# A change to a kernel

A Trainium2 kernel in raw Bass. Each change is traced through the code before it is run; then its result is given, and at the end why.

## The inputs

From the reference program:

~~~python
D_MODEL = 1024
BATCH = 1
SEQ = 512
DEPTH = 1
S5_GROUPS = 16
S5_GROUP_DIM = 16
S5_WIDTH = S5_GROUPS * S5_GROUP_DIM
S5_STATE = 64
S5_DT_MIN = 1e-3
S5_DT_MAX = 1e-1
MLSTM_HEADS = 4
MLSTM_HEAD_DIM = 96
MLSTM_WIDTH = MLSTM_HEADS * MLSTM_HEAD_DIM
MLSTM_CHUNK = 128
CONV_WIDTH = 4
FOX_HEADS = 6
FOX_HEAD_DIM = 64
FOX_WIDTH = FOX_HEADS * FOX_HEAD_DIM
FOX_BLOCK = 128
N_BRANCHES = 3
FFN_HIDDEN = -(-8 * D_MODEL // (3 * 256)) * 256
EPS = 1e-6
IN_SIZES = (S5_WIDTH,
            MLSTM_WIDTH,
            MLSTM_WIDTH,
            MLSTM_WIDTH,
            MLSTM_HEADS,
            MLSTM_HEADS,
            FOX_WIDTH,
            FOX_WIDTH,
            FOX_WIDTH,
            FOX_HEADS,
            N_BRANCHES * D_MODEL)
N_IN = S5_WIDTH + 3 * MLSTM_WIDTH + 2 * MLSTM_HEADS + 3 * FOX_WIDTH + FOX_HEADS + N_BRANCHES * D_MODEL
kernel_name = 'hybrid_s5_mlstm_fox_adaln'
~~~

The reference program's inputs, by name, type and shape:

~~~text
x: float32 [1, 512, 1024]
c: float32 [1, 1024]
mod_w: float32 [1, 1024, 6144]
mod_b: float32 [1, 6144]
norm1_g: float32 [1, 1024]
norm2_g: float32 [1, 1024]
w_in: float32 [1, 1024, 5646]
b_in: float32 [1, 5646]
s5_a_re: float32 [1, 16, 64]
s5_a_im: float32 [1, 16, 64]
s5_log_dt: float32 [1, 16]
s5_b_re: float32 [1, 16, 64, 16]
s5_b_im: float32 [1, 16, 64, 16]
s5_c_re: float32 [1, 16, 16, 64]
s5_c_im: float32 [1, 16, 16, 64]
s5_d: float32 [1, 256]
s5_w_glu: float32 [1, 256, 256]
mlstm_conv_w: float32 [1, 4, 384]
mlstm_conv_b: float32 [1, 384]
mlstm_wq: float32 [1, 4, 96, 96]
mlstm_wk: float32 [1, 4, 96, 96]
mlstm_norm_g: float32 [1, 384]
w_up_s5: float32 [1, 256, 1024]
w_up_mlstm: float32 [1, 384, 1024]
w_up_fox: float32 [1, 384, 1024]
w_out: float32 [1, 1024, 1024]
ffn_w1: float32 [1, 1024, 2816]
ffn_w3: float32 [1, 1024, 2816]
ffn_w2: float32 [1, 2816, 1024]
final_g: float32 [1024]
~~~

## The kernel

This version passes the check below. Parts that the changes do not touch are left out, as marked.

~~~python
import math
from contextlib import ExitStack
import concourse.bass as bass
from concourse import mybir
F32 = mybir.dt.float32
F32R = mybir.dt.float32r
I32 = mybir.dt.int32
ALU = mybir.AluOpType
ACT = mybir.ActivationFunctionType
AX = mybir.AxisListType
P = 128
D = 1024
KB = D // P
L = 512
# ... lines 15 to 18 left out
S5W, GD, NST = 256, 16, 64
NS5 = S5W // GD * NST // P
MH, MD = 4, 96
MW = MH * MD
FH, FD = 6, 64
# ... lines 24 to 38 left out
A_CHUNKS = ([("u", i) for i in range(2)] + [("mqk", i) for i in range(3)] + [("f", 0)]
# ... lines 40 to 58 left out
def build(nc, x, c, mod_w, mod_b, norm1_g, norm2_g, w_in, b_in, a_re, a_im, log_dt, b_re, b_im,
# ... lines 60 to 62 left out
    with es:
        base = (nc.sbuf_base + 127) // 128 * 128
        KiB = 1024
        def at(name, shape, dt, kib):
            return nc.alloc_sbuf_tensor_at(name, shape, dt, offset=base + int(kib * KiB))
        def sem(name):
            return es.enter_context(nc.semaphore(name))
# ... lines 70 to 79 left out
        ones = sm("ones", [P])
# ... lines 81 to 92 left out
        bq8 = sm("bq8", [3])
# ... lines 94 to 99 left out
        sel = sm("sel", [10], F32R)
# ... lines 101 to 104 left out
        emt = sm("emt", [NT, MH])
        mden = sm("mden", [2, NT])
        mrms = sm("mrms", [NT * MH])
        nmx = sm("nmx", [2])
        rsum = sm("rsum", [NT * FH])
        rinv = sm("rinv", [NT * FH])
# ... lines 111 to 133 left out
        pb = at("pb", [P, 2, L], F32, 111)
        xnT = at("xnT", [P, KB, L], F32, 99)
        hs = at("hs", [P, 2, L], F32, 121)
# ... lines 137 to 149 stand in the diff
        ctmp = at("ctmp", [P, L], F32, X + 11.5)
        tpos = at("tpos", [P, P], F32, X + 11.5)
        bT = at("bT", [P, 2, NS5, P], F32, X + 13.5)
        qr = at("qr", [MD, 2, L], F32, X + 13.5)
        kr = at("kr", [MD, 2, L], F32, X + 17.5)
        bpad = at("bpad", [P, 2, NS5, 4, 2, GD], F32, X + 21.5)
        pf = at("pf", [P, 2, L], F32, X + 21.5)
        pt = at("pt", [P, 2, L], F32, X + 25.5)
# ... lines 158 to 167 stand in the diff
        modB = at("modB", [P, 4, 2 * D], F32, Z)
        fcum = at("fcum", [10, L], F32, Z + 36.125)
        rows1 = at("rows1", [P, P], F32, Z + 36.125)
        rows2 = at("rows2", [P, P], F32, Z + 36.625)
        negm = at("negm", [MH, L], F32, Z + 38.125)
        bsrc = at("bsrc", [P, 2, NS5, GD], F32, Z + 38.125)
        bbar = at("bbar", [P, 2, NS5, GD], F32, Z + 39.125)
        nft = at("nft", [42, 2, L], F32R, Z + 40.125)
        negr = at("negr", [36, L], F32R, Z + 42.125)
        bx = at("bx", [P, 2, NS5, GD], F32, Z + 40.125)
        by = at("by", [P, 2, NS5, GD], F32, Z + 41.125)
        dy = at("dy", [P, 2, NS5, 32], F32, Z + 40.125)
        dx = at("dx", [P, 2, NS5, 32], F32, Z + 44.125)
        cdup = at("cdup", [P, 2, 2, 2, NST], F32, Z + 42.125)
        fo = at("fo", [P, FW], F32, Z + 44.125)
# ... lines 183 to 193 stand in the diff
                at("macc2", [P, D], F32, X + 21.5), at("macc3", [P, D], F32, 107)]
# ... lines 195 to 201 stand in the diff
        htm2 = at("htm2", [P, 4, L], F32, 131)
        whi4 = at("whi4", [P, 4, KB, P], F32R, 55)
        a_hi = at("a_hi", [P, NF, L], F32R, 71)
# ... lines 205 to 221 left out
        s_small = sem("small_weights_loaded")
# ... lines 223 to 247 left out
        s_xt = sem("x_transposed")
        s_xnc = sem("x_transposed_copied")
        s_hhi = sem("h_hi_ready")
# ... lines 251 to 256 stand in the diff
        s_tab = sem("s5_tables")
        s_bpad = sem("s5_b_placed")
        s_bt = sem("s5_b_transposed")
# ... lines 260 to 285 left out
        s_cx = sem("conv_silu")
        s_vt = sem("v_transposed")
        s_vc = sem("v_copied")
        s_pad = sem("padding_zeroed")
        s_mqk = sem("mlstm_qk_product")
# ... lines 291 to 304 left out
        s_fs = sem("fox_scores")
# ... lines 306 to 353 left out
        row = 0
# ... lines 355 to 370 left out
        PE_COLS = ((1280, 1792), (1792, 2048))
# ... lines 372 to 376 left out
        MQK_AT = [18 + 3 * h for h in range(MH)]
# ... lines 378 to 388 left out
        def _(sp_):
# ... lines 390 to 395 left out
            for k in range(KB):
                sp_.dma_start((modA, modB)[k // 4][:, k % 4], mod_w[k * P:(k + 1) * P, 0:2 * D]
                              ).then_inc(s_mod0[k], 16)
                if k == 1:
                    for src, n, r in ROWS1[5:]:
                        sp_.dma_start(rows1[r:r + n, :], src).then_inc(s_rows1, 16)
            for s in range(3):
                sp_.dma_start(raw[:, s], win_cols(*A_CHUNKS[s])).then_inc(w_loaded[s], 16)
            sp_.dma_start(bsrc[:, 0], b_re.rearrange("(i g) n p -> (g n) i p", g=2)).then_inc(s_s5w, 16)
            sp_.dma_start(bsrc[:, 1], b_im.rearrange("(i g) n p -> (g n) i p", g=2)).then_inc(s_s5w, 16)
            for q, src in enumerate((c_re, c_im)):
                for dup in range(2):
                    sp_.dma_start(cdup[:, q, :, dup, :], src.rearrange("(i g) p n -> (g p) i n", g=8)
                                  ).then_inc(s_s5w, 16)
            sp_.wait_ge(s_zero, 2)
            for c0, n, at0 in ((OFF_MF, MH, 0), (OFF_FF, FH, MH), (OFF_MI, MH, 32)):
# ... lines 412 to 418 stand in the diff
                    sp_.dma_start(wqk[p0:p1, 6 * q + e, :], src[h, d0:d0 + p1 - p0, :]).then_inc(s_small, 16)
            for s in range(4, NA):
                sp_.wait_ge(w_mm, s - 3)
                if s == S_F:
                    for c0, n, at0 in ((OFF_MF, MH, 0), (OFF_FF, FH, MH), (OFF_MI, MH, 32)):
# ... lines 424 to 426 left out
                else:
                    sp_.dma_start(raw[:, s % 4], win_cols(*A_CHUNKS[s])).then_inc(w_loaded[s % 4], 16)
                if s == 8:
                    sp_.wait_ge(s_evac, A_CHUNKS.index(("u", 1)) + 1)
                    for j in range(4):
# ... lines 432 to 437 stand in the diff
                        for b in range(4):
                            sp_.dma_start(y5[32 * b:32 * b + 32, :, j, :],
# ... lines 440 to 462 left out
            sp_.dma_start(gfin[:], final_g.rearrange("(a n) -> a n", a=1).broadcast_to([P, D])).then_inc(s_gf, 16)
# ... lines 464 to 486 left out
        def _(pool):
# ... lines 488 to 490 left out
            nc.gpsimd.memset(ones[:], 1.0).then_inc(s_const, 1)
# ... lines 492 to 498 left out
            nc.gpsimd.memset(wqk[:], 0.0).then_inc(s_pad, 1)
# ... lines 500 to 502 left out
            def link(ins):
                steps[0] += 1
                ins.then_inc(pool_step, 1)
                pool.wait_ge(pool_step, steps[0])
# ... lines 507 to 516 left out
            def decay():
# ... lines 518 to 520 left out
                ts(c_(PK), c_(PK), MAGIC, None, ALU.subtract)
# ... lines 522 to 535 left out
                T(c_(M4), c_(M4), c_(M4), ALU.mult).then_inc(s_mag, 1)
            pool.wait_ge(s_t3, 1)
            decay()
# ... lines 539 to 545 stand in the diff
                    dst = pm[:, PJ[j]:PJ[j] + P]
                    nc.gpsimd.affine_select(out=dst, in_=dst, compare_op=ALU.is_ge, fill=0.0, base=0,
                                            pattern=[[1, P]], channel_multiplier=-1).then_inc(s_mk, 1)
# ... lines 549 to 557 left out
            for k in H2_POOL:
                pool.wait_ge(s_hf, k + 1)
                T(h_lo[:, k], htm2[:, k % 4], h_hi[:, k].bitcast(F32), ALU.subtract).then_inc(s_hlop, 1)
# ... lines 561 to 569 left out
        def _(act):
            steps = [0]
            def link(ins):
                steps[0] += 1
                ins.then_inc(act_step, 1)
                act.wait_ge(act_step, steps[0])
# ... lines 576 to 579 left out
            act.dma_start(rows2[104:112, :].rearrange("i (j n) -> i j n", n=32),
                          s5_d.rearrange("(i n) -> i n", n=32).unsqueeze(1).broadcast_to([NS5, 4, 32])
                          ).then_inc(s_rows, 16)
            for src, n, r in ROWS1[:5]:
                act.dma_start(rows1[r:r + n, :], src).then_inc(s_rows1, 16)
# ... lines 585 to 592 left out
            A(rstd[:], ssq[:], ACT.Sqrt, bias=epst[:, 0:1], scale=1.0 / D).then_inc(s_std, 1)
            act.wait_ge(s_scal, 1)
            A(sp[:, SN], sp[:, TH], ACT.Sin).then_inc(s_trig, 1)
            A(sp[:, SH], sp[:, TH], ACT.Sin, scale=0.5).then_inc(s_trig, 1)
            def tables():
                act.wait_ge(s_ang, NS5)
                A(tab_s[:], tab_c[:], ACT.Sin, scale=TURN).then_inc(s_tab, 1)
                link(A(tab_c[:], tab_c[:], ACT.Abs))
                A(tab_c[:], tab_c[:], ACT.Sin, bias=halfpi[:, 0:1], scale=-TURN).then_inc(s_tab, 1)
            def hi(s):
# ... lines 603 to 605 left out
                if s == S_F:
                    A(w_high(s)[:, :, 0:10], raw[:, s % 4, :, 0:10], ACT.Copy)
                    A(w_high(s)[:, :, 32:36], raw[:, s % 4, :, 32:36], ACT.Copy).then_inc(w_hi, 1)
                else:
                    A(w_high(s), raw[:, s % 4], ACT.Copy).then_inc(w_hi, 1)
            def evac(s):
                kind, i = A_CHUNKS[s]
# ... lines 613 to 619 stand in the diff
                b = vec[:, vb:vb + 1]
                if kind == "u":
                    A(uj[:, i], src[:].rearrange("p (c j) -> p j c", j=4), ACT.Identity, bias=b).then_inc(s_evac, 1)
                elif kind in ("mqk", "fk"):
                    dst = {"mqk": mqk, "fk": kf}[kind]
                    A(dst[:, i], src[:], ACT.Identity, bias=b).then_inc(s_evac, 1)
                elif kind in ("mv", "fv"):
                    v = i + 3 * (kind == "fv")
                    if v >= 2:
                        act.wait_ge(s_vt, v - 1)
                    A(vtmp[:, v % 2], src[:], ACT.Identity, bias=b).then_inc(s_evac, 1)
                elif kind == "mo":
# ... lines 632 to 642 stand in the diff
                    if i == 12:
                        act.wait_ge(s_slabd, 4 * KB)
                    if i == 20:
# ... lines 646 to 648 left out
                    A(gates[:, i], src[:], ACT.Tanh, bias=hb[:, i:i + 1], scale=0.5).then_inc(s_evac, 1)
            def v_copy(v):
                act.wait_ge(s_vt, v + 1)
                src = ps[6][:].rearrange("p (t n) -> p t n", n=P)
                if v >= 3:
                    A(vf[:, :, (v - 3) * P:(v - 2) * P], src, ACT.Copy).then_inc(s_vc, 1)
                    return
                if v == 0:
                    act.wait_ge(s_mod1, 2)
                cuts = sorted({v * P, (v + 1) * P} | {m for m in range(0, MW, MD) if v * P < m < (v + 1) * P})
                for c0, c1 in zip(cuts, cuts[1:]):
# ... lines 660 to 665 stand in the diff
                if n >= 2:
                    act.wait_ge(s_fv, n - 1)
                A(pt[:, n % 2, 0:P * (t + 1)], ps[5][:, 0:P * (t + 1)], ACT.Copy).then_inc(s_fc, 1)
            def fox_exp(n):
                t, h = divmod(n, FH)
# ... lines 671 to 675 left out
                ln = P * (t + 1)
                A(pf[:, n % 2, 0:ln], ps[3 + n % 2][:, 0:ln], ACT.Exp, bias=nmx[:, n % 2:n % 2 + 1],
                  accum_out=rsum[:, n:n + 1]).then_inc(s_fe, 1)
            def fox_hi(t):
                act.wait_ge(s_foc, t + 1)
                A(yf_hi[:, :, t * P:(t + 1) * P], fox[:, :, t * P:(t + 1) * P], ACT.Copy).then_inc(s_yhi, 1)
            def row_copy(n):
                act.wait_ge(s_mrow, n + 1)
                ln = PE_COLS[n][1] - PE_COLS[n][0]
                A(modrow[:, n, 0:ln], ps[4 + n][0:1, 0:ln], ACT.Copy).then_inc(s_mrowc, 1)
            for k in range(KB):
                act.wait_ge(s_xt, k + 1)
                A(xnT[:, k], ps[k % 4][:], ACT.Copy).then_inc(s_xnc, 1)
# ... lines 689 to 692 left out
            for k in range(KB):
                act.wait_ge(s_modc, 2 + 2 * (k // 4))
                b, g = modc[:, k:k + 1], gs1[:, k:k + 1]
                if k % 2:
                    if k >= 3:
                        act.wait_ge(s_hlo, k - 1)
                    A(hs[:, 1], xnT[:, k], ACT.Identity, bias=b, scale=g).then_inc(s_hs, 1)
                A(h_hi[:, k], xnT[:, k], ACT.Identity, bias=b, scale=g).then_inc(s_hhi, 1)
            hi(2)
            hi(3)
            for t in range(1, S_F1):
# ... lines 704 to 711 left out
                if t == B_AT + 3:
                    act.wait_ge(s_bt, 4)
                    for g in range(4):
                        q, ut = divmod(g, 2)
                        A(bT[:, q, 4 * ut:4 * ut + 4, :].rearrange("p a b -> p (a b)"), ps[BT_BANK[g]][:],
                          ACT.Copy).then_inc(s_btc, 1)
                    blocks = bpad[:].rearrange("n q i j g p -> n (q i) j (g p)")
                    A(blocks[:, :, 0:3], blocks[:, :, 3:4].broadcast_to([P, 16, 3, 32]), ACT.Copy).then_inc(s_brep, 1)
                for ut in range(2):
                    if t == KM_AT[ut] + 3:
# ... lines 722 to 724 left out
                        for j in range(4):
                            ins = A(hkr[32 * j:32 * j + 32, 4 * ut:4 * ut + 4, 32 * j:P],
                                    lag[32 * j:32 * j + 32, :, 0:P - 32 * j], ACT.Copy)
                        ins.then_inc(s_kc, 1)
                if t == 16:
                    link(A(lf[:], fz[0:10, :], ACT.Abs))
                    link(A(lf[:], lf[:], ACT.Exp, scale=-1.0))
                    A(lf[:], lf[:], ACT.Ln, bias=1.0).then_inc(s_ln, 1)
# ... lines 733 to 735 left out
                if t in (10, 12, 14):
                    ci = (t - 10) // 2
                    act.wait_ge(s_conv, ci + 1)
                    if ci:
                        act.wait_ge(s_cx, ci)
                    A(ctmp[:], cx[:, ci], ACT.Tanh, scale=0.5).then_inc(s_convt, 1)
# ... lines 742 to 746 left out
                for h in range(MH):
                    a = MQK_AT[h]
                    if t == a + 3:
                        act.wait_ge(s_mqk, h + 1)
# ... lines 751 to 754 left out
                        A(qr[:, h % 2, :], ps[2][0:MD, :], ACT.Copy, scale=0.5).then_inc(s_mqkc, 1)
                        A(kr[:, h % 2, :], ps[5][0:MD, :], ACT.Copy, scale=0.5 * MD ** -0.5).then_inc(s_mqkc, 1)
# ... lines 757 to 761 left out
                for i in range(2):
                    if t == 33 + 2 * i:
                        act.wait_ge(s_glu, i + 1)
                        act.wait_ge(s_ymm, 2)
                        A(pb[:, i], ps[(2, 7)[i]][:], ACT.Tanh, scale=0.5).then_inc(s_glut, 1)
                if t == 36:
                    act.wait_ge(s_mvar, 1)
                    A(mrms[:], mrms[:], ACT.Sqrt, bias=epst[:, 0:1], scale=1.0 / MD).then_inc(s_mstd, 1)
                if t == 38:
                    act.wait_ge(s_y5, 2)
                    act.wait_ge(s_ms, NT * MH)
                    for i in range(2):
                        A(ys_hi[:, i].rearrange("p (c j) -> p j c", j=4), y5[:, i], ACT.Copy,
                          scale=0.5).then_inc(s_yhi, 1)
                if t == 42:
# ... lines 777 to 782 stand in the diff
                if 0 <= p < 12:
                    fox_exp(2 * p)
                if 0 <= p - 1 < 12:
# ... lines 786 to 795 left out
                if 0 <= n < KB:
                    act.wait_ge(s_x2t, n + 1)
                    A(xT[:, n], ps[6][:], ACT.Copy).then_inc(s_x2c, 1)
                n = t - S_UP - 3
                if 0 <= n < KB:
                    for m in ([n - 1] if n else []) + ([n] if n == KB - 1 else []):
                        act.wait_ge(s_sum, 2 * (m + 1))
                        A(m_hi[:, m], mt[m % 2][:, 0], ACT.Copy, scale=0.5).then_inc(s_mhi, 1)
# ... lines 804 to 809 left out
            def scaled(n):
                A(x1g[:, n], xT[:, n], ACT.Copy, scale=gs2[:, n:n + 1]).then_inc(s_x1g, 1)
# ... lines 812 to 816 left out
            for n in range(S_F1 - 3 - S_OUT, KB):
                if n == KB - 1:
                    act.wait_ge(w_mm, S_F1 - 1)
                    for s in range(S_F1, S_F1 + 2):
                        act.wait_ge(w_loaded[s % 4], SLOT_LOADS[s])
                        A(whi4[:, s % 4], raw[:, s % 4], ACT.Copy).then_inc(w_hi, 1)
# ... lines 823 to 827 left out
            A(rstd[:], ps[5][:, 0:NT], ACT.Sqrt, bias=epst[:, 0:1], scale=1.0 / D).then_inc(s_std, 1)
            act.wait_ge(w_loaded[(S_F1 + 2) % 4], SLOT_LOADS[S_F1 + 2])
            A(whi4[:, (S_F1 + 2) % 4], raw[:, (S_F1 + 2) % 4], ACT.Copy).then_inc(w_hi, 1)
            for k in range(KB):
# ... lines 832 to 835 left out
                A(h_hi[:, k], htmp[:, k % 4], ACT.Identity, bias=b).then_inc(s_hf, 1)
# ... lines 837 to 839 left out
            A(whi4[:, s % 4], raw[:, s % 4], ACT.Copy).then_inc(w_hi, 1)
            def silu_pair(i, u):
# ... lines 842 to 845 left out
                A(a_hi[:, bass.ds(n, 1), :].rearrange("p a b -> p (a b)"), aa[:, u], ACT.Copy).then_inc(s_ahi, 1)
            with act.Fori(0, NF // 2 - 1) as i:
                for u in range(2):
                    silu_pair(i, u)
                    for w in range(2):
# ... lines 851 to 853 left out
                        A(whi4[:, s % 4], raw[:, s % 4], ACT.Copy).then_inc(w_hi, 1)
            def hi_w2(q):
# ... lines 856 to 859 left out
                A(whi4[:, s % 4, 0:nk], raw[:, s % 4, 0:nk], ACT.Copy).then_inc(w_hi, 1)
# ... lines 861 to 865 left out
            for n in (NF - 2, NF - 1):
# ... lines 867 to 870 left out
                A(a_hi[:, n], aa[:, u], ACT.Copy).then_inc(s_ahi, 1)
# ... lines 872 to 882 left out
            A(rstd[:], ps[6][:, 8:8 + NT], ACT.Sqrt, bias=epst[:, 0:1], scale=1.0 / D).then_inc(s_std, 1)
            for t in range(NT):
                act.wait_ge(s_std, 4)
                act.wait_ge(s_og, t + 1)
                A(otok[:, t, 0:512], otok[:, t, 0:512], ACT.Copy, scale=rstd[:, t:t + 1]).then_inc(s_oa, 1)
        @block.vector
        def _(dve):
            V = nc.vector
            steps = [0]
            def link(ins):
                steps[0] += 1
                ins.then_inc(dve_step, 1)
                dve.wait_ge(dve_step, steps[0])
# ... lines 896 to 911 left out
            def vectors():
# ... lines 913 to 916 left out
                V.tensor_scalar(bq8[:], vec[:, fq0:fq0 + 3], FD ** -0.5, None, ALU.mult).then_inc(s_halfb, 1)
# ... lines 918 to 1012 left out
            def c_masked():
                dve.wait_ge(s_ct, 1)
                dve.wait_ge(s_bpad, 4)
                for q in range(2):
                    V.tensor_tensor(dall[:, q, :, 0, :], ps[5][:, 256 * q:256 * q + 256].rearrange("n (i p) -> n i p", p=32),
                                    bmask[:, q].unsqueeze(1).broadcast_to([P, NS5, 32]), ALU.mult).then_inc(s_ctc, 1)
# ... lines 1019 to 1042 left out
            def lo(s):
                dve.wait_ge(w_hi, s + 1)
                if s == S_F:
                    V.tensor_tensor(wlo[:, s % 4, :, 0:10], raw[:, s % 4, :, 0:10],
                                    w_high(s)[:, :, 0:10].bitcast(F32), ALU.subtract)
                    V.tensor_tensor(wlo[:, s % 4, :, 32:36], raw[:, s % 4, :, 32:36],
                                    w_high(s)[:, :, 32:36].bitcast(F32), ALU.subtract).then_inc(w_lo, 1)
                else:
                    V.tensor_tensor(wlo[:, s % 4], raw[:, s % 4], w_high(s).bitcast(F32),
                                    ALU.subtract).then_inc(w_lo, 1)
# ... lines 1053 to 1067 left out
            for k in range(KB):
# ... lines 1069 to 1080 left out
                V.tensor_tensor(h_lo[:, k], hs[:, k % 2], h_hi[:, k].bitcast(F32), ALU.subtract).then_inc(s_hlo, 1)
            lo(2)
            lo(3)
            def s5_rotate(ut):
# ... lines 1085 to 1096 left out
                V.tensor_tensor(pp[:, 1], pp[:, 1], pq[:, 1], ALU.subtract).then_inc(s_rot, 1)
            def s5_scan(ut):
                dve.wait_ge(s_rot, ut + 1)
                for i in range(4):
                    decay = sp[:, M4, 4 * ut + i:4 * ut + i + 1].broadcast_to([P, P])
                    cols = slice(i * P, (i + 1) * P)
# ... lines 1103 to 1105 left out
            def s5_back(ut):
# ... lines 1107 to 1113 left out
                for q in range(2):
                    a, b = (w[:, q].rearrange("p (i c) -> p i c", c=P)[:, :, 0:P - 1] for w in (pp, pq))
                    ins = V.tensor_tensor(sst[:, q, 4 * ut:4 * ut + 4, 1:P], a, b, ALU.add if q else ALU.subtract)
# ... lines 1117 to 1123 left out
            def forget_rows():
                link(V.memset(rt[:], 0.0))
                dve.wait_ge(s_ln, 1)
                link(V.scalar_tensor_tensor(out=lf[:], in0=fz[0:10, :], scalar=0.0, in1=lf[:],
                                            op0=ALU.min, op1=ALU.subtract))
                link(V.tensor_tensor_scan(fcum[:], ones[0:10, 0:1].broadcast_to([10, L]), lf[:], 0.0,
                                          ALU.mult, ALU.add))
                link(V.tensor_copy(rt[0:MH, :], fz[32:36, :]))
                link(V.tensor_tensor(rt[0:MH, :], rt[0:MH, :], fcum[0:MH, :], ALU.subtract))
                link(V.tensor_tensor_scan(negm[:], rt[0:MH, :], rt[0:MH, :], 0.0, ALU.max, ALU.max))
                link(V.tensor_tensor(rt[32:36, :], negm[:], fcum[0:MH, :], ALU.add))
                link(V.tensor_scalar(rt[32:36, :], rt[32:36, :], -1.0, None, ALU.mult))
                V.tensor_scalar(negm[:], negm[:], -1.0, None, ALU.mult).then_inc(s_rt, 1)
            def m_rows():
                dve.wait_ge(s_rt, 1)
                link(V.tensor_scalar(negr[:], ones[0:36, 0:1].broadcast_to([36, L]), 0.0, None, ALU.mult))
                link(V.tensor_copy(negr[0:MH, :], negm[:]))
                link(V.tensor_tensor(negr[32:36, :], negm[:], negr[0:MH, :].bitcast(F32), ALU.subtract))
                link(V.tensor_scalar(sel[0:42, :], ones[0:42, 0:1].broadcast_to([42, 10]), 0.0, None, ALU.mult))
                link(V.tensor_copy(sel[0:10, :], ident[0:10, 0:10]))
                V.tensor_copy(sel[32:42, :], ident[32:42, 32:42]).then_inc(s_rows_m, 1)
            def conv(i):
                dve.wait_ge(s_evac, A_CHUNKS.index(("mqk", i)) + 1)
                def wc(tap):
                    return vec[:, V_CW + 3 * tap + i:V_CW + 3 * tap + i + 1]
# ... lines 1149 to 1157 left out
                        ins.then_inc(s_conv, 1)
            m_bank = {0: (3, 0), 1: (4, 0), 3: (4, 384), 2: (7, 0)}
            def m_args(h):
# ... lines 1161 to 1166 stand in the diff
            def m_weight(h):
                for j in range(NT):
                    dve.wait_ge(s_ms, NT * h + j + 1)
# ... lines 1170 to 1186 left out
            def m_variance():
                dve.wait_ge(s_mh, MH)
                link(V.tensor_tensor(msq[:], hall[:], hall[:], ALU.mult))
                V.tensor_reduce(mrms[:], msq[:].rearrange("p t (h n) -> p (t h) n", n=MD), AX.X,
# ... lines 1191 to 1195 left out
            def m_out(i):
                dve.wait_ge(s_mt, i + 1)
                V.scalar_tensor_tensor(out=hm[:, i], in0=mo[:, i], scalar=1.0, in1=ps[(2, 7, 2)[i]][:],
                                       op0=ALU.add, op1=ALU.mult).then_inc(s_hm, 1)
            def nft_row(t):
                if t >= 2:
                    dve.wait_ge(s_fs, FH * (t - 1))
                ln = P * (t + 1)
                if t == 0:
                    dve.wait_ge(s_ms, NT * MH)
                    link(V.tensor_scalar(nft[:], ones[0:42, 0:2].unsqueeze(2).broadcast_to([42, 2, L]), 0.0, None,
                                         ALU.mult))
                else:
                    dve.wait_ge(s_nft, t)
                v, n_hi = tmpp[0:10, 0:ln], nft[0:10, t % 2, 0:ln]
# ... lines 1211 to 1216 stand in the diff
                dve.wait_ge(s_fs, n + 1)
                if n >= 2:
                    dve.wait_ge(s_fe, n - 1)
                link(V.tensor_tensor(b[:, P * t:P * t + P], b[:, P * t:P * t + P], negmask[:], ALU.add))
                V.tensor_reduce(nmx[:, n % 2:n % 2 + 1], b[:, 0:P * (t + 1)], AX.X, ALU.max,
                                negate=True).then_inc(s_fm, 1)
            def fox_out(t):
                dve.wait_ge(s_fe, FH * (t + 1))
                link(V.reciprocal(rinv[:, FH * t:FH * t + FH], rsum[:, FH * t:FH * t + FH]))
                dve.wait_ge(s_fv, FH * (t + 1))
# ... lines 1227 to 1230 left out
                V.tensor_tensor(fo[:].rearrange("p (h n) -> p h n", n=FD),
                                ps[6][:, 0:FW].rearrange("p (h n) -> p h n", n=FD),
                                bcast(rinv[:, FH * t:FH * t + FH], FD), ALU.mult).then_inc(s_fo, 1)
            def fox_out_copy(t):
                dve.wait_ge(s_fot, t + 1)
                V.tensor_copy(fox[:, :, t * P:(t + 1) * P],
                              ps[5][:, 0:FW].rearrange("p (i n) -> p i n", n=P)).then_inc(s_foc, 1)
            def fox_lo(t):
                dve.wait_ge(s_yhi, 5 + t + 1)
                sl = slice(t * P, (t + 1) * P)
                V.tensor_tensor(yf_lo[:, :, sl], fox[:, :, sl], yf_hi[:, :, sl].bitcast(F32),
                                ALU.subtract).then_inc(s_ylo, 1)
            def merge_lo(n):
                dve.wait_ge(s_mhi, n + 1)
                V.scalar_tensor_tensor(out=m_lo[:, n], in0=mt[n % 2][:, 0], scalar=0.5,
                                       in1=m_hi[:, n].bitcast(F32), op0=ALU.mult,
                                       op1=ALU.subtract).then_inc(s_mlo, 1)
            def gated(n):
# ... lines 1249 to 1252 left out
                m0, banks = mt[n % 2], ((0, 1, 2), (3, 4, 7))[n % 2]
# ... lines 1254 to 1286 left out
            for t in range(1, S_F1):
# ... lines 1288 to 1340 left out
                if t in (11, 13, 15):
                    i = (t - 11) // 2
                    dve.wait_ge(s_convt, i + 1)
                    V.scalar_tensor_tensor(out=cx[:, i], in0=ctmp[:], scalar=1.0, in1=cx[:, i],
                                           op0=ALU.add, op1=ALU.mult).then_inc(s_cx, 1)
                for h in range(MH):
# ... lines 1347 to 1362 left out
                if t == 38:
                    for i in range(2):
                        dve.wait_ge(s_yhi, i + 1)
                        V.scalar_tensor_tensor(out=ys_lo[:, i].rearrange("p (c j) -> p j c", j=4), in0=y5[:, i],
                                               scalar=0.5,
                                               in1=ys_hi[:, i].bitcast(F32).rearrange("p (c j) -> p j c", j=4),
                                               op0=ALU.mult, op1=ALU.subtract).then_inc(s_ylo, 1)
# ... lines 1370 to 1374 left out
                if t == 42:
                    for i in range(3):
                        dve.wait_ge(s_yhi, 2 + i + 1)
# ... lines 1378 to 1383 stand in the diff
                if 0 <= p < 12:
                    fox_max(2 * p)
                    fox_max(2 * p + 1)
# ... lines 1387 to 1412 left out
            def lo4(s):
                dve.wait_ge(w_hi, s + 1)
                V.tensor_tensor(wlo[:, s % 4], raw[:, s % 4], whi4[:, s % 4].bitcast(F32),
                                ALU.subtract).then_inc(w_lo, 1)
# ... lines 1417 to 1422 left out
            def h2_lo(k):
                dve.wait_ge(s_hf, k + 1)
                V.scalar_tensor_tensor(out=h_lo[:, k], in0=htmp[:, k % 4], scalar=modc[:, 24 + k:25 + k],
                                       in1=h_hi[:, k].bitcast(F32), op0=ALU.add, op1=ALU.subtract
# ... lines 1427 to 1442 left out
            def act_product(n, u, dst):
# ... lines 1444 to 1448 left out
                V.tensor_tensor(dst(a_lo), aa[:, u], dst(a_hi).bitcast(F32), ALU.subtract).then_inc(s_alo, 1)
            with dve.Fori(0, NF // 2 - 1) as i:
                for u in range(2):
                    n = i * 2 + u
                    act_product(n, u, lambda a: a[:, bass.ds(n, 1), :].rearrange("p a b -> p (a b)"))
                    for w in range(2):
                        s = S_F1 + 4 + 2 * u + w
                        dve.wait_ge(w_hi, i * 4 + (s + 1))
                        V.tensor_tensor(wlo[:, s % 4], raw[:, s % 4], whi4[:, s % 4].bitcast(F32),
                                        ALU.subtract).then_inc(w_lo, 1)
            def lo_w2(q):
# ... lines 1460 to 1462 left out
                V.tensor_tensor(wlo[:, s % 4, 0:nk], raw[:, s % 4, 0:nk], whi4[:, s % 4, 0:nk].bitcast(F32),
                                ALU.subtract).then_inc(w_lo, 1)
# ... lines 1465 to 1490 left out
        def _(pe):
            mm = nc.tensor.matmul
# ... lines 1493 to 1567 left out
            def s5_in(ut):
# ... lines 1569 to 1571 left out
                for i in range(4 * ut, 4 * ut + 4):
                    for q in range(2):
                        ins = mm(ps[VIN_BANK[ut][q]][:, (i % 4) * P:(i % 4 + 1) * P], bT[:, q, i, :], u4[:, i],
                                 start=True, stop=True)
                ins.then_inc(s_vin, 1)
            def s5_lags(ut):
# ... lines 1578 to 1581 left out
                for i in range(4 * ut, 4 * ut + 4):
                    for q in range(2):
                        ins = mm(ps[5][:, (i % 4) * P:(i % 4 + 1) * P],
# ... lines 1585 to 1587 left out
            def s5_y(ut):
# ... lines 1589 to 1592 left out
                for i in range(4 * ut, 4 * ut + 4):
                    dst = ps[Y5_BANK[ut]][:, (i % 4) * P:(i % 4 + 1) * P]
                    for q in range(2):
                        mm(dst, dall[:, q, i, 1:5, :].rearrange("n k p -> n (k p)"), sst[:, q, i],
                           start=(q == 0), stop=False)
                    ins = mm(dst, hkr[:, i], u4[:, i], start=False, stop=True)
                ins.then_inc(s_ymm, 1)
            def v_transposes(v):
                pe.wait_ge(s_evac, A_CHUNKS.index(("mv", 0)) + v + 1)
                if v:
                    pe.wait_ge(s_vc, v)
                for t in range(NT):
                    ins = tr(ps[6][:, t * P:(t + 1) * P], vtmp[:, v % 2, t * P:(t + 1) * P], ident[:])
# ... lines 1606 to 1612 stand in the diff
                    pe.wait_ge(s_rot, 2)
                    pe.wait_ge(s_kc, 2)
                if h >= 2:
# ... lines 1616 to 1619 left out
                for q, bank in enumerate((2, 5)):
                    for n, (e, tile) in enumerate(parts):
                        ins = mm(ps[bank][0:MD, :], wqk[:, 6 * q + e, :], cx[:, tile], start=(n == 0),
                                 stop=(n == len(parts) - 1))
                ins.then_inc(s_mqk, 1)
            def m_scores(h):
# ... lines 1626 to 1633 left out
                mm(ps[6][:], sel[0:36, h:h + 1].broadcast_to([36, P]), negr[:], start=True, stop=True)
# ... lines 1635 to 1637 left out
                for j in range(NT):
                    b, c0 = {0: (3, 0), 1: (4, 0), 3: (4, 384), 2: (7, 0)}[j]
                    mm(ps[b][:, c0:c0 + L - P * j], kr[:, h % 2, j * P:(j + 1) * P], qr[:, h % 2, j * P:L],
                       start=True, stop=True).then_inc(s_ms, 1)
            def m_numerators(h):
                pe.wait_ge(s_mk, NT * (h + 1))
                pe.wait_ge(s_pad, 2)
                if h < MH - 1:
                    pe.wait_ge(s_mqkc, 2 * (h + 2))
                for t in range(NT):
                    for j in range(t + 1):
                        c0 = PJ[j] + P * (t - j)
                        ins = mm(ps[5][:, t * (MD + 1):(t + 1) * (MD + 1)], pm[:, c0:c0 + P], vm[:, j, h, :],
# ... lines 1651 to 1656 stand in the diff
                    pe.wait_ge(s_late, 2)
                else:
                    pe.wait_ge(s_mp, NT * MH)
                for k in range(2):
                    ins = mm(ps[(2, 7)[n]][:], wglu[:, k, n * P:(n + 1) * P],
# ... lines 1662 to 1672 left out
            def fox_scores(n):
                t, h = divmod(n, FH)
                ln = P * (t + 1)
                pe.wait_ge(s_nft, t + 1)
                if n >= 2:
# ... lines 1678 to 1689 stand in the diff
                if n:
                    pe.wait_ge(s_fc, n)
                else:
                    pe.wait_ge(s_mh, MH)
# ... lines 1694 to 1698 left out
            def fox_pv(n):
                t, h = divmod(n, FH)
# ... lines 1701 to 1703 left out
                for j in range(t + 1):
                    ins = mm(ps[6][:, FD * h:FD * h + FD], pt[:, n % 2, j * P:(j + 1) * P],
                             vf[:, j, FD * h:FD * h + FD], start=(j == 0), stop=(j == t))
# ... lines 1707 to 1721 left out
            def late_mod(g):
                pe.wait_ge(s_slabd, KB * (g + 1))
                pe.wait_ge(*((s_mqkc, 2 * 3), (s_mqkc, 2 * 4), (s_md, NT * MH), (s_hm, 2))[g])
                for i in range(KB):
                    ins = mm(ps[LATE_BANK[g]][:, i:i + 1], macc[g][:, i * P:(i + 1) * P], ones[:, 0:1],
# ... lines 1727 to 1791 left out
            for s in range(2, NA):
                pe.wait_ge(w_lo, s + 1)
                pe.wait_ge(s_evac, s - 1)
# ... lines 1795 to 1810 left out
            for n in range(KB):
# ... lines 1812 to 1814 left out
                if n == 0:
                    pe.wait_ge(s_evac, NA)
                    pe.wait_ge(s_hm, 3)
                elif n == 1:
                    pe.wait_ge(s_fe, NT * FH)
# ... lines 1820 to 1867 left out
            for k in range(KB):
                if k in H2_POOL:
                    pe.wait_ge(s_hlop, H2_POOL.index(k) + 1)
# ... lines 1871 to 1950 left out
~~~

## The check

Each version is built for the chip and then run in the instruction-level simulator with its race detector on. The run must end, and the outputs must be finite and agree with the reference within bounds. A version can fail by a data race, a semaphore race, a deadlock, NaN or inf, wrong values, a read of memory that it has not written, or a refusal by the build. The simulator fills memory that was never written with NaN and refuses most reads of bytes that still belong to an earlier tile. The race detector takes semaphore waits and drains, with what follows from them, as order. Queue order serves between TensorE's matmuls and transposes, except in the row-tile case below; on another engine it does not order a compute instruction's write after an earlier compute instruction's read, whatever the distance. It also counts as data races, when nothing orders them, two engines on one PSUM bank and 32-partition quadrant, reads included; two matmuls from different row tiles of one tiling mode into one bank and quadrant; and two Pool instructions in which different Q7 cores both read or both write the same 16 partitions, the cores being counted from each operand's start partition. A wait on an engine's compute instruction covers its earlier compute instructions. Most reads of SBUF or PSUM bytes last written under another tensor's name are refused, padding included.

## Change 1, to the kernel above

~~~diff
--- before.py
+++ after.py
@@ -137,13 +137,13 @@
         xtok = at("xtok", [P, NT, D], F32, 115)
         y5 = at("y5", [P, 2, 4, P], F32, 115)
         cx = at("cx", [P, 3, L], F32, 119)
-        hm = at("hm", [P, 3, L], F32, 119)
+        khi = [at("khi0", [P, 3, L], F32R, 119), at("khi1", [P, 3, L], F32R, 131)]
         mqk = at("mqk", [P, 3, L], F32, 125)
         hall = at("hall", [P, NT, MW], F32, 125)
         ym_hi = at("ym_hi", [P, 3, L], F32R, 125)
         X = 131
         wqk = at("wqk", [P, 12, MD], F32, X)
-        wglu = at("wglu", [P, 2, S5W], F32, X + 4.5)
+        wglu = at("wglu", [P, 2, S5W], F32, X + 11.5)
         pm = at("pm", [P, 1280], F32, X + 6.5)
         vtmp = at("vtmp", [P, 2, L], F32, X + 6.5)
         tmpa = at("tmpa", [P, 2, L], F32, X + 6.5)
@@ -158,10 +158,12 @@
         Z = X + 29.5
         vm = at("vm", [P, NT, MH, MD + 1], F32, Z)
         msq = at("msq", [P, NT, MW], F32, Z)
+        hm = at("hm", [P, 3, L], F32, Z)
         mo = at("mo", [P, 3, L], F32, Z + 6.125)
         vf = at("vf", [P, NT, FW], F32, Z + 12.125)
-        qpad = at("qpad", [P, FH, L], F32, Z + 18.125)
+        qst = at("qst", [P, FH, L], F32R, Z + 18.125)
         kf = at("kf", [P, 3, L], F32, Z + 30.125)
+        klo = at("klo", [P, 3, L], F32R, Z + 30.125)
         fz = at("fz", [36, L], F32, Z + 30.125)
         rt = at("rt", [36, L], F32, Z + 32.125)
         lf = at("lf", [10, L], F32, Z + 34.125)
@@ -183,11 +185,11 @@
         tmpp = at("tmpp", [P, L], F32, Z + 44.125)
         modrow = at("modrow", [1, 2, 512], F32, Z + 32.125)
         assert Z + 46.125 <= 207.5
-        fox = at("fox", [P, 3, L], F32, X)
-        ym_lo = at("ym_lo", [P, 3, L], F32R, X + 6)
+        fox = at("fox", [P, 3, L], F32, X + 6)
+        ym_lo = at("ym_lo", [P, 3, L], F32R, Z)
         ys_hi = at("ys_hi", [P, 2, L], F32R, X + 13.5)
         ys_lo = at("ys_lo", [P, 2, L], F32R, X + 17.5)
-        yf_hi = at("yf_hi", [P, 3, L], F32R, Z)
+        yf_hi = at("yf_hi", [P, 3, L], F32R, X)
         yf_lo = at("yf_lo", [P, 3, L], F32R, Z + 6)
         slab = at("slab", [P, 4, D], F32, 91)
         macc = [at("macc0", [P, D], F32, X + 21.5), at("macc1", [P, D], F32, X + 25.5),
@@ -195,7 +197,7 @@
         XT = Z + 12.125
         xtok2 = at("xtok2", [P, NT, D], F32, XT)
         xT = at("xT", [P, KB, L], F32, XT + 16)
-        mt = [at("mt0", [P, 3, L], F32, 115), at("mt1", [P, 3, L], F32, X)]
+        mt = [at("mt0", [P, 3, L], F32, 115), at("mt1", [P, 3, L], F32, X + 6)]
         sq = at("sq", [P, 2, L], F32, 115)
         sqa = at("sqa", [P, L], F32, 121)
         htmp = at("htmp", [P, 4, L], F32, 123)
@@ -251,6 +253,11 @@
         s_hs = sem("h_in_float32")
         s_hlo = sem("h_lo_ready")
         s_evac = sem("w_in_chunk_out")
+        s_wglu = sem("w_glu_loaded")
+        s_qhi = sem("fox_q_hi")
+        s_qlo = sem("fox_q_lo")
+        s_khi = sem("fox_k_hi")
+        s_klo = sem("fox_k_lo")
         s_scal = sem("s5_scalar_inputs")
         s_trig = sem("s5_trig")
         s_ang = sem("s5_angles")
@@ -412,7 +419,6 @@
                 sp_.dma_start(fbias[at0:at0 + n, :], b_in[c0:c0 + n].rearrange("(n a) -> n a", a=1)
                               ).then_inc(s_small, 16)
             sp_.dma_start(raw[:, 3], win_cols(*A_CHUNKS[3])).then_inc(w_loaded[3], 16)
-            sp_.dma_start(wglu[:], w_glu.rearrange("(k p) n -> p k n", p=P)).then_inc(s_small, 16)
             sp_.wait_ge(s_pad, 1)
             for q, src in enumerate((wq, wk)):
                 for e, (h, _, p0, p1, d0) in enumerate(HEAD_PARTS):
@@ -432,6 +438,9 @@
                         for b in range(4):
                             sp_.dma_start(u4[32 * j:32 * j + 32, b::4, :],
                                           uj[32 * b:32 * b + 32, :, j, :]).then_inc(s_u4, 16)
+                if s == 22:
+                    sp_.wait_ge(s_cx, 3)
+                    sp_.dma_start(wglu[:], w_glu.rearrange("(k p) n -> p k n", p=P)).then_inc(s_wglu, 16)
                 if s == 25:
                     sp_.wait_ge(s_gelu, 2)
                     for j in range(4):
@@ -539,7 +548,6 @@
             pool.wait_ge(s_mod1, 2)
             pool.wait_ge(s_hlo, KB)
             nc.gpsimd.memset(vm[:, :, :, MD], 1.0).then_inc(s_pad, 1)
-            nc.gpsimd.memset(qpad[:], 0.0).then_inc(s_pad, 1)
             for h in range(MH):
                 for j in range(NT):
                     pool.wait_ge(s_mp, NT * h + j + 1)
@@ -613,7 +621,7 @@
                 src = ps[s % 2]
                 act.wait_ge(w_mm, s + 1)
                 if kind == "f":
-                    act.wait_ge(s_small, 16 * 16)
+                    act.wait_ge(s_small, 16 * 15)
                     A(fz[:], src[0:36, :], ACT.Identity, bias=fbias[0:36, 0:1]).then_inc(s_evac, 1)
                     return
                 vb = V_BIN + VB[kind] + i
@@ -632,11 +640,14 @@
                     act.wait_ge(s_halfb, 4)
                     A(mo[:, i], src[:], ACT.Tanh, bias=hb[:, 24 + i:25 + i], scale=0.5).then_inc(s_evac, 1)
                 elif kind == "fq":
-                    act.wait_ge(s_pad, 3)
-                    A(qpad[0:FD, 2 * i, :], src[0:FD, :], ACT.Identity, bias=bq8[0:FD, i:i + 1],
-                      scale=FD ** -0.5)
-                    A(qpad[FD:P, 2 * i + 1, :], src[FD:P, :], ACT.Identity,
-                      bias=bq8[FD:P, i:i + 1], scale=FD ** -0.5).then_inc(s_evac, 1)
+                    act.wait_ge(s_vt, 6)
+                    if i == 2:
+                        act.wait_ge(s_qlo, 1)
+                    q = vtmp[:, i % 2]
+                    A(q, src[:], ACT.Identity, bias=bq8[:, i:i + 1], scale=FD ** -0.5).then_inc(s_evac, 1)
+                    act.wait_ge(s_evac, s + 1)
+                    A(qst[0:FD, 2 * i], q[0:FD], ACT.Copy)
+                    A(qst[FD:P, 2 * i + 1], q[FD:P], ACT.Copy).then_inc(s_qhi, 1)
                 else:
                     if i == 0:
                         act.wait_ge(s_ymm, 2)
@@ -660,6 +671,14 @@
                     h, d0 = divmod(c0, MD)
                     ins = A(vm[:, :, h, d0:d0 + c1 - c0], src[:, :, c0 - v * P:c1 - v * P], ACT.Copy)
                 ins.then_inc(s_vc, 1)
+            def fox_k_hi(i):
+                act.wait_ge(s_mqk, MH)
+                act.wait_ge(s_evac, A_CHUNKS.index(("fk", i)) + 1)
+                even, odd = (khi[h // 3][:, h % 3] for h in (2 * i, 2 * i + 1))
+                A(even[0:FD], kf[0:FD, i], ACT.Copy)
+                A(odd[FD:P], kf[FD:P, i], ACT.Copy)
+                A(even[FD:P], kf[0:FD, i], ACT.Copy)
+                A(odd[0:FD], kf[FD:P, i], ACT.Copy).then_inc(s_khi, 1)
             def fox_copy(n):
                 t, h = divmod(n, FH)
                 act.wait_ge(s_ft, n + 1)
@@ -777,6 +796,8 @@
                     act.wait_ge(s_hm, 3)
                     for i in range(3):
                         A(ym_hi[:, i], hm[:, i], ACT.Identity, scale=ngh[:, i:i + 1]).then_inc(s_yhi, 1)
+                if 30 <= t < 33:
+                    fox_k_hi(t - 30)
                 p = t - FOX_AT - 3
                 if 0 <= p - 2 < 12:
                     fox_copy(2 * (p - 2) + 1)
@@ -1161,6 +1182,8 @@
                 dve.wait_ge(s_ms, NT * h + 1)
                 if h:
                     dve.wait_ge(s_mnum, h)
+                else:
+                    dve.wait_ge(s_qlo, 3)
                 for j in range(NT):
                     V.tensor_scalar(pm[:, PJ[j]:PJ[j] + L - P * j], ps[6][:, P * j:L], gt[:, j, h:h + 1], 0.0,
                                     ALU.add, ALU.min).then_inc(s_md, 1)
@@ -1211,6 +1234,17 @@
                 link(V.tensor_scalar(v, fcum[:, 0:ln], fcum[:, P * t:P * t + 1], -1.0, ALU.subtract, ALU.mult))
                 link(V.tensor_copy(n_hi, v))
                 V.tensor_tensor(nft[32:42, t % 2, 0:ln], v, n_hi.bitcast(F32), ALU.subtract).then_inc(s_nft, 1)
+            def fox_q_lo(i):
+                dve.wait_ge(s_qhi, i + 1)
+                q = vtmp[:, i % 2]
+                V.tensor_tensor(qst[FD:P, 2 * i], q[0:FD], qst[0:FD, 2 * i].bitcast(F32), ALU.subtract)
+                V.tensor_tensor(qst[0:FD, 2 * i + 1], q[FD:P], qst[FD:P, 2 * i + 1].bitcast(F32),
+                                ALU.subtract).then_inc(s_qlo, 1)
+            def fox_k_lo(i):
+                dve.wait_ge(s_khi, i + 1)
+                even, odd = (khi[h // 3][:, h % 3] for h in (2 * i, 2 * i + 1))
+                V.tensor_tensor(klo[0:FD, i], kf[0:FD, i], even[0:FD].bitcast(F32), ALU.subtract)
+                V.tensor_tensor(klo[FD:P, i], kf[FD:P, i], odd[FD:P].bitcast(F32), ALU.subtract).then_inc(s_klo, 1)
             def fox_max(n):
                 t, h = divmod(n, FH)
                 b = ps[3 + n % 2]
@@ -1378,6 +1412,10 @@
                         V.scalar_tensor_tensor(out=ym_lo[:, i], in0=hm[:, i], scalar=ngh[:, i:i + 1],
                                                in1=ym_hi[:, i].bitcast(F32), op0=ALU.mult,
                                                op1=ALU.subtract).then_inc(s_ylo, 1)
+                if 19 <= t < 22:
+                    fox_q_lo(t - 19)
+                if 30 <= t < 33:
+                    fox_k_lo(t - 30)
                 if t in (32, 34, 36):
                     nft_row((t - 32) // 2)
                 p = t - FOX_AT - 3
@@ -1606,7 +1644,7 @@
                 ins.then_inc(s_vt, 1)
             def m_qk(h):
                 pe.wait_ge(s_cx, 3)
-                pe.wait_ge(s_small, 16 * 16)
+                pe.wait_ge(s_small, 16 * 15)
                 if h:
                     pe.wait_ge(s_mqkc, 2 * h)
                 else:
@@ -1651,6 +1689,7 @@
                                  start=(j == 0), stop=(j == t))
                 ins.then_inc(s_mnum, 1)
             def glu(n):
+                pe.wait_ge(s_wglu, 16)
                 pe.wait_ge(s_y5l, 16 * 16)
                 if n == 0:
                     pe.wait_ge(s_mqkc, 2 * MH)
@@ -1678,12 +1717,15 @@
                     pe.wait_ge(s_fe, n - 1)
                 else:
                     pe.wait_ge(s_mp, NT * MH)
-                    pe.wait_ge(s_evac, A_CHUNKS.index(("fk", 2)) + 1)
+                    pe.wait_ge(s_qlo, 3)
+                if t == 0:
+                    pe.wait_ge(s_klo, h // 2 + 1)
                 b = ps[3 + n % 2][:, 0:ln]
                 mm(b, sel[0:42, MH + h:MH + h + 1].broadcast_to([42, P]), nft[:, t % 2, 0:ln],
                    start=True, stop=False)
-                mm(b, qpad[:, h, t * P:(t + 1) * P], kf[:, h // 2, 0:ln], start=False,
-                   stop=True).then_inc(s_fs, 1)
+                own, q = slice(FD * (h % 2), FD * (h % 2) + FD), qst[:, h, t * P:(t + 1) * P]
+                mm(b, q, khi[h // 3][:, h % 3, 0:ln], start=False, stop=False)
+                mm(b, q[own], klo[own, h // 2, 0:ln], start=False, stop=True).then_inc(s_fs, 1)
             def fox_transposes(n, outs):
                 t, h = divmod(n, FH)
                 pe.wait_ge(s_fe, n + 1)
~~~

### Trace

1. Hunks in order.
   - `hm` moves from 119 to Z; `khi0` is at 119 and `khi1` at 131 (= X), each [P,3,L] F32R, 6 KiB.
   - `wglu` moves from X+4.5 to X+11.5 (2 KiB).
   - `qpad` becomes `qst` F32R at Z+18.125; `klo` F32R aliases `kf` at Z+30.125.
   - `fox` moves to X+6, `ym_lo` to Z, `yf_hi` to X, `mt1` to X+6.
   - Five semaphores are new. The `wglu` load moves to s == 22, after `s_cx` 3.
   - The `qpad` memset goes, and the `s_small` total drops from 16*16 to 16*15.
   - "fq" evacuation goes through `vtmp`; `fox_k_hi`, `fox_q_lo` and `fox_k_lo` are new.
   - `m_args`, `glu` and `fox_scores` change.

2. Counts. The moved `wglu` load removes one `s_small` increment of 16, so 15 remain, matching both waits. `s_pad` falls from three increments to two (`wqk`, `vm`); `m_numerators` waits `s_pad` 2, and the old 3 is gone. Was the `vm` memset the second before? It precedes the `qpad` memset on Pool, so yes.

3. Chunk positions. `A_CHUNKS` begins u0,u1,mqk0-2,f, and its rest is left out. `v_transposes` uses mv index + v for v up to 5, so mv and fv are contiguous: six chunks. Then 6-11 are mv/fv if they follow f at once. DVE's `fox_q_lo(i)` sits at t = 19,20,21 and `fox_k_lo` at 30-32. `MQK_AT` is 18,21,24,27. fq, fk and mo positions are not printed; `kf` shares bytes with `fz`, `rt`, `lf`, so fk must follow the forget work (t=16 on).

4. `vtmp` for q. `vtmp` at X+6.5 is 4 KiB, to X+10.5. It aliases `pm` (X+6.5 to X+11.5) and `tmpa`. The ACT write waits `s_vt` 6, so all transposes have read it. q0 uses slot 0, q1 slot 1, q2 slot 0 after `s_qlo` 1. `pm` is first written in `m_args(0)`, which now waits `s_qlo` 3. Does that deadlock? DVE calls `fox_q_lo` at t=19..21; `m_args(0)` comes no sooner than the score product. The position inside iteration t is unprinted: the `for h in range(MH)` loop at 1346 precedes the new calls at 1412. ACT copies qr/kr for h=0 at t = a+3 = 21. PE scores would then follow, and DVE's `m_args(0)` after them. If it ran at t=21, before `fox_q_lo(2)` in the same iteration, it would wait on itself; the offset is not printed. The scores come after `s_mqkc` in ACT's iteration 21, which suggests DVE t=22 or later.

5. `wglu` at X+11.5 to X+13.5. `ctmp` (X+11.5, 2 KiB) and `tpos` share it. DVE reads of `ctmp` end with `s_cx` 3, which the load awaits; `tpos` belongs to the early S5 set-up, before conv. `pm` ends at X+6.5+5 = X+11.5, so they touch without overlapping. `bT` begins at X+13.5. Later `fox` at X+6 runs to X+12, over `wglu`'s first 0.5 KiB: X+11.5 to X+12 on every partition. `fox` is written by `fox_out_copy`, after `s_fot`, fox heads done. `glu` reads `wglu` at about t=30-33 on PE, and `fox_transposes` follow on PE, then out-transposes; completion of a later PE instruction covers earlier ones. DVE's wait `s_fot` orders it.

6. `fox` X+6..X+12 over `pm` (X+6.5..11.5). The last readers of `pm` are the `m_numerators` matmuls, earlier on PE, covered likewise by `s_fot`. `wqk` at X is 12*96*4 = 4608 bytes = 4.5 KiB, to X+4.5. `wqk` readers are `m_qk`, and `fox_k_hi` waits `s_mqk` MH, so `khi1` (X..X+6) may overwrite. What lies in X+4.5..X+6? Formerly `wglu`; now nothing. `khi1` ends at X+6, `fox` begins there.

7. `khi0` at 119..125 overlaps `cx` (119, 6 KiB); `cx` is read by `m_qk`, closed by `s_mqk` MH. `y5` is [P,2,4,P] = 4 KiB at 115..119, so no overlap. `hs` at 121..125 and `xtok` at 115..131 are early; their use precedes `cx` writes. Does `pb` (111..115) collide? No.

8. `fox_k_hi` at ACT t=30..32 needs `s_mqk` 4: `m_qk(3)` at MQK_AT 27. It needs evac fk i as well. ACT's own evac at iteration t handles chunks near t, so fk2 must be evacuated by t=32. The old `fox_scores(0)` waited on evac fk2 and ran near FOX_AT; ACT's `fox_exp(0)` is at FOX_AT+3, and nft_row at 32. So FOX_AT is about 31. fk order unprinted; `mo` and gates fill the rest. With f=5, mv/fv 6-11, 9 more chunks (fq, fk, mo) are 12-20, gates 21-44; S_F1 loop fits. "fq" must reach by 21.

9. `klo` aliases `kf`. `fox_k_lo` writes klo[0:FD,i] from kf[0:FD,i] in place: the same address under a different name, element by element at the same offset. Race question: ACT reads of `kf` (four copies) are covered by `s_khi` on the last. `klo` readers on PE: `s_klo`. Is reading `kf` afterwards needed? fk_hi(i+1) reads kf[:,i+1], not yet overwritten by klo i. Fine. In-place dtype F32/F32R are both 4 bytes.

10. Split halves. `qst[FD:P, 2i] = q[0:FD] - qst[0:FD,2i]` crosses partitions 0→64; both inputs start at partition 0, the output at 64. The odd one has inputs at 64 and output at 0. Both inputs share a quadrant, as the Trainium skill's VectorE page asks. In `fox_k_lo`, `kf[0:FD]` and `even[0:FD]` both start at 0; `kf[FD:P]` and `odd[FD:P]` both at 64. Algebra for even h: qst = [q_hi; q_lo], khi = [k_hi; k_hi]; the product is q·k_hi. Then q[own] = qst[0:64] = q_hi times `klo[0:64]`. Odd: qst[64:128] = hi, [0:64] = lo; khi both k_hi; own = 64:128 is hi, `klo[64:128]`. Right. `h // 3, h % 3` agrees on both sides; for i=1, heads 2 and 3 land in khi0[2], khi1[0].

11. Row tiles. The last matmul has K=64, row tile at 0 or 64, into the bank just written by a full-K matmul. `sel[0:42]` has K=42, taking a 64-row tile at 0. For odd h the klo matmul sits at row 64. The check counts two matmuls from different row tiles of *one tiling mode* into one bank and quadrant. The sequence in bank 3+n%2: K=42 (a 64-row tile at row 0), K=128 (full), then K=64 at row 64 (odd h). First and third are both 64-row mode, rows 0 and 64, same bank, quadrants 0-3. Is there an order between them? The K=128 matmul stands between and shares both row groups: it cannot start until the first tile's rows are done, as a full-array step in another mode, but only if the detector treats mode change as order.

12. With n odd, h is odd (FH=6 even), so bank 4 always takes odd heads: scores n and n+2 are parted by `s_fe` waits. Inside one n, the pair is sel-tile (0) and klo-tile (64), with no semaphore between. TensorE queue order "serves except across row tiles" of one mode; a full-mode matmul lies between, to which the first is ordered and which is ordered before the third (different modes), so the order chains. This closes under the stated wording, with some residue. `s_fs` rides on the last.

13. `hm`, `ym_lo` at Z alias. `hm` at Z..Z+6 shares `vm` (Z, 4*4*97*4 = 6208 bytes = 6.0625 KiB) and `msq` (6 KiB). `msq` is read by DVE's `m_variance` reduce, with `hm` written later on DVE by `m_out`; m_out waits `s_mt`, PE transposes that need the normalised `hall`, which need `s_mstd` from ACT, itself after `s_mvar`, hung on the variance. Closed. `ym_lo[:, i]` is written in place over `hm[:, i]` by one DVE instruction reading `hm[:, i]`; ACT's read of `hm[:, i]` is closed by `s_yhi` 2+i+1. `yf_lo` at Z+6 is unaffected; `mo` at Z+6.125 is as before.

14. `yf_hi` at X over `khi1` (X..X+6). `fox_hi(t)` on ACT writes yf_hi[:, :, tP:(t+1)P] after `s_foc` t+1, that is after row block t. But `khi1` holds heads 3-5 keys for all L, read by `fox_scores` of later blocks t+1..3 (columns 0:ln). `fox_hi(0)` writes columns 0:128 of each of the three lanes at X: the very columns 0:128 of `khi1`, needed by every later block. When is `fox_hi(t)` called? The lines 786-795 that call it are left out; 24 scores run over 12 iterations from FOX_AT, and `s_yhi`, `s_foc` count up to block t. DVE's `fox_lo(t)` waits `s_yhi` 5+t+1 with a per-block slice. If the calls are per block, some scores of later blocks may read overwritten keys. Before the change `yf_hi` was at Z, over `vm`, dead then; the move beyond `khi1` matters. The alternative is calls all after the last score; `fox` was not shared with it.

15. Does `fox_hi`'s only wait, `s_foc` t+1, order the write after PE's later scores? For t=0 `s_foc` 1 follows `s_fot` 1 on PE, at about score n=15, while n up to 23 still read `khi1`. Even if called at the end of ACT's list, ACT's earlier `fox_exp(23)` wait `s_fm`/`s_fs` would order it; called per block, it does not. Reading tiles last written as `yf_hi` under the name `khi1` would also be refused. For t=3 all scores are done.

16. Other new `fox` and `mt1` overlap: both at X+6, merge use after `yf_lo`, as before relative to each other. `macc2` at X+21.5 untouched.

17. Weighing. Step 14 is the heaviest: its outcome hangs on the unprinted call place. `ym_hi`'s wait indexes `s_yhi` 2+i+1 with the ym at t=42 and yf from 5 on, so the fox_hi increments must come after ACT's t=42 block. The fox exps are at iterations FOX_AT+3 to FOX_AT+14. The code's author moved `yf_hi` onto `khi1` with `fox` clear of it, which suggests calls after the scores, yet printed lines do not prove it. The row-tile order of step 11 is the second risk. The forecast leans to a pass, with the riskiest access `yf_hi` over `khi1`, closed only if ACT has run `fox_exp(23)` first; a data race is the alternative.

Verdict before the run: it passes the check (chance of passing: 57 in 100).

### Result

The version failed with a data race.

~~~text
PsumBankConflict: PSUM bank conflict (core 0): PE WRITE(bank4) and the earlier PE WRITE(bank4) both use PSUM bank 4, partitions 0-31, and nothing orders them: the earlier instruction is PE instruction #1031 and engine PE is only synchronized with PE instructions through #1001. PSUM collision: two Tensor Engine matmuls from different row tiles (stationary operands at SBUF partitions 0 and 64, tiling mode 64x128) write the same PSUM bank quadrant (partitions 0-127 and 0-127) without ordering. The PE array runs different row tiles of one tiling mode concurrently; on trn2 this is NRT error 1004 (PSUM_COLLISION) at 4 or more fp32 columns per matmul and silently wrong sums at 1-2 columns.
Prior Instruction I-4301 :  PE Matmult wait:S[fox_k_lo]>=1 out=[dt.float32@bank4_set:[[512, 128], [1, 128]]] in=[dt.float32r@nft_146_set:[[1024, 42], [1, 128]], dt.float32r@sel_71_set+5:[[10, 42], [0, 128]]] start_tensor_calc=True stop_tensor_calc=False tile_size=(64, 128) tile_position=(0, 0) 
Current Instruction I-4303 :  PE Matmult out=[dt.float32@bank4_set:[[512, 128], [1, 128]]] in=[dt.float32r@klo_135_set+98304:[[1536, 64], [1, 128]], dt.float32r@qst_133_set+197120:[[3072, 64], [1, 128]]] start_tensor_calc=False stop_tensor_calc=True tile_size=(64, 128) tile_position=(64, 0)  update:S[fox_scores]++1
~~~

## Trying a fix

Step 11 names this pair; step 12 closes it wrongly. I-4301 (`sel`/`nft`, tile_position (0, 0)) and I-4303 (`klo`, (64, 0)) share mode 64x128 and bank 4. The full-K `khi` matmul between does not order them. Odd heads need a completion wait; even heads stay at row 0.

~~~diff
--- before.py
+++ after.py
@@ -259,4 +259,5 @@
         s_khi = sem("fox_k_hi")
         s_klo = sem("fox_k_lo")
+        s_fbias = sem("fox_bias_product")
         s_scal = sem("s5_scalar_inputs")
         s_trig = sem("s5_trig")
@@ -1723,7 +1724,9 @@
                 b = ps[3 + n % 2][:, 0:ln]
                 mm(b, sel[0:42, MH + h:MH + h + 1].broadcast_to([42, P]), nft[:, t % 2, 0:ln],
-                   start=True, stop=False)
+                   start=True, stop=False).then_inc(s_fbias, 1)
                 own, q = slice(FD * (h % 2), FD * (h % 2) + FD), qst[:, h, t * P:(t + 1) * P]
                 mm(b, q, khi[h // 3][:, h % 3, 0:ln], start=False, stop=False)
+                if h % 2:
+                    pe.wait_ge(s_fbias, n + 1)
                 mm(b, q[own], klo[own, h // 2, 0:ln], start=False, stop=True).then_inc(s_fs, 1)
             def fox_transposes(n, outs):
~~~

Each score adds one to `s_fbias`, so `n + 1` covers the forget matmul of the same head before `klo` starts at row 64; it is issued earlier, so no deadlock arises. Reuse of the bank by n + 2 is ordered through `s_fe`. One more semaphore is used. The main risk is a hidden race: `fox_hi` may write `yf_hi` over `khi1` while later scores still read it. Chance of passing: 52 in 100.

The patched version passed the check.

The run confirms that the wait before the `klo` matmul, at odd heads only, closes the pair of row tiles in each odd head; the patched version was not run on a chip. It cures the fault and keeps the split of q and k. The price is one semaphore and, at each odd head, a wait in TensorE's queue for the completion of the `sel` matmul. The race over `khi1`, which the forecast feared without the calls of `fox_hi`, did not show. No other printed place needs the wait.

## Why change 1 failed

The rule comes from the check: queue order serves between TensorE's matmuls and transposes, except across row tiles of one tiling mode in one bank and quadrant. The message shows that a matmul of another mode in between earns no credit. The Trainium skill's PSUM page reports a measured collision of two matmuls from different row tiles of one mode in one bank and quadrant. Before the change the K=42 matmul was followed by a full-K `qpad` one, so no tile stood at row 64. Whether a chip collides with the full-array matmul between is not run, and in-order start and completion of matmuls leaves it unsettled.

The trace in hindsight. Step 12 went wrong. Step 11 had the exact pair, "First and third are both 64-row mode, rows 0 and 64, same bank", and asked whether anything orders them. Step 12 noted "no semaphore between", yet closed it with "the order chains" through the full-mode matmul. That assumed that a change of tiling mode creates order, which nothing printed states. `mm(b, q, khi[h // 3][:, h % 3, 0:ln], start=False, stop=False)` carried no wait or increment, so the pair was open for every odd head, whatever the left-out lines hold. Step 17 then ranked it second, below step 14.

Step 14's suspicion, `yf_hi` over `khi1`, is not a fault the runs show: the patched version keeps that placement and passes the check, though the calls of `fox_hi` are left out.

To carry over. When a change makes two matmuls from different row tiles of one tiling mode write one bank and quadrant, as here a `klo` matmul at partition 64 after a `sel` matmul at partition 0, look for a semaphore wait, a chain of waits, or an explicit drain, that puts the completion of the first before the second. Being in one accumulation group does not order them, and for this check neither does a full-K matmul in between.
